# A change to a kernel

A Trainium2 kernel in raw Bass. Each change is traced through the code before it is run; then its result is given, and at the end why.

## The inputs

From the reference program:

~~~python
D_MODEL = 1024
BATCH = 1
SEQ = 1024
DEPTH = 2
CHUNK = 64
N_META = 16
S5_WIDTH = D_MODEL // 2
S5_GROUP = 16
S5_GROUPS = S5_WIDTH // S5_GROUP
S5_STATE = 64
S5_DT_MIN = 1e-3
S5_DT_MAX = 1e-1
DA_HEADS = 4
DA_HEAD_DIM = 64
DA_WIDTH = DA_HEADS * 2 * DA_HEAD_DIM
Q_BLOCK = 128
D_RNN = 1280
LRU_BLOCKS = 10
LRU_BLOCK_W = D_RNN // LRU_BLOCKS
CONV_WIDTH = 4
LRU_C = 8.0
N_GROUPS = 4
EXPERTS_PER_GROUP = 8
N_EXPERTS = N_GROUPS * EXPERTS_PER_GROUP
TOP_K_FINE = 2
D_EXPERT = 512
EXPERT_BLOCK = 128
ALPHA = (2 * DEPTH) ** 0.25
BETA = (8 * DEPTH) ** -0.25
LN_EPS = 1e-5
NEG_INF = -1e30
kernel_name = "hybrid_s5_diffattn_rglru_hmoe_block"
F32 = jnp.float32
~~~

The reference program's inputs, by name, type and shape:

~~~text
x: float32 [1, 1024, 1024]
meta: float32 [16, 1024]
l0_ln1_g: float32 [1024]
l0_ln1_b: float32 [1024]
l0_w_in: float32 [1024, 2048]
l0_s5_lambda_re: float32 [32, 64]
l0_s5_lambda_im: float32 [32, 64]
l0_s5_log_dt: float32 [32]
l0_s5_b_re: float32 [32, 64, 16]
l0_s5_b_im: float32 [32, 64, 16]
l0_s5_c_re: float32 [32, 16, 64]
l0_s5_c_im: float32 [32, 16, 64]
l0_s5_d: float32 [512]
l0_s5_w_glu: float32 [512, 512]
l0_s5_b_glu: float32 [512]
l0_da_lq1: float32 [64]
l0_da_lk1: float32 [64]
l0_da_lq2: float32 [64]
l0_da_lk2: float32 [64]
l0_da_subln_g: float32 [128]
l0_w_out: float32 [1024, 1024]
l0_ln2_g: float32 [1024]
l0_ln2_b: float32 [1024]
l0_moe_w_coarse: float32 [1024, 4]
l0_moe_b_coarse: float32 [4]
l0_moe_w_fine: float32 [4, 1024, 8]
l0_moe_b_fine: float32 [4, 8]
l0_moe_w_gate: float32 [32, 1024, 512]
l0_moe_w_up: float32 [32, 1024, 512]
l0_moe_w_down: float32 [32, 512, 1024]
l1_ln1_g: float32 [1024]
l1_ln1_b: float32 [1024]
l1_w_in: float32 [1024, 2560]
l1_conv_w: float32 [4, 1280]
l1_conv_b: float32 [1280]
l1_lru_w_a: float32 [10, 128, 128]
l1_lru_b_a: float32 [1280]
l1_lru_w_x: float32 [10, 128, 128]
l1_lru_b_x: float32 [1280]
l1_lru_lambda: float32 [1280]
l1_w_out: float32 [1280, 1024]
l1_ln2_g: float32 [1024]
l1_ln2_b: float32 [1024]
l1_moe_w_coarse: float32 [1024, 4]
l1_moe_b_coarse: float32 [4]
l1_moe_w_fine: float32 [4, 1024, 8]
l1_moe_b_fine: float32 [4, 8]
l1_moe_w_gate: float32 [32, 1024, 512]
l1_moe_w_up: float32 [32, 1024, 512]
l1_moe_w_down: float32 [32, 512, 1024]
~~~

## The kernel

This version passes the check below. Parts that the changes do not touch are left out, as marked.

~~~python
from contextlib import ExitStack
import numpy as np
import concourse.bass as bass
from concourse import mybir
P = 128
F32 = mybir.dt.float32
I32 = mybir.dt.int32
U32 = mybir.dt.uint32
ALU = mybir.AluOpType
ACT = mybir.ActivationFunctionType
AX_X = mybir.AxisListType.X
ds = bass.ds
D = 1024
KD = D // P
N_META = 16
SEQ = 1024
T = N_META + SEQ
TILES = [(0, N_META)] + [(N_META + P * i, P) for i in range(SEQ // P)]
NT = len(TILES)
# ... lines 20 to 25 left out
HEADS = 4
HEAD_DIM = 64
LAM_INIT = 0.2
NEG = -1e30
# ... lines 30 to 43 left out
class Place:
    def __init__(self, nc, start):
        self.nc, self.at = nc, start
    def __call__(self, name, shape, dt=F32):
        self.at = (self.at + 31) // 32 * 32
        t = self.nc.alloc_sbuf_tensor_at(name, [P] + shape, dt, offset=self.at)
        self.at += int(np.prod(shape)) * 4
        assert self.at <= self.nc.sbuf_usable_end, (name, self.at)
        return t
class Order:
    def __init__(self, eng, sem):
        self.eng, self.sem, self.base, self.k = eng, sem, 0, 0
    def __call__(self, ins, wait=True):
# ... lines 57 to 63 left out
        self.outer, self.per = self.base + self.k, per
# ... lines 65 to 70 left out
def make_constants(nc, K):
    made = K.sem("identity_made")
    with nc.Block() as block:
        @block.gpsimd
        def _(pool):
            pool.memset(K.ident[:], 0.0).then_inc(made, 1)
            pool.wait_ge(made, 1)
            pool.affine_select(out=K.ident[:], in_=K.ident[:], compare_op=ALU.not_equal, fill=1.0, base=0,
                               pattern=[[-1, P]], channel_multiplier=1).then_inc(made, 1)
            pool.wait_ge(made, 2)
def s5_and_projections(nc, K, A):
    yT, qT, kT, v_rows = K.yT, K.qT, K.kT, K.v_rows
# ... lines 83 to 93 left out
    at = Place(nc, K.free_loop)
    u = at("s5_u", [S5_PAIRS, STEPS])
    loop_at = at.at
    X = [[at(f"s5_x{b}{c}", [4, 2, WIN + 1]) for c in range(2)] for b in range(2)]
    tv, tg = ([at(f"s5_t{x}{i}", [2, 2, WIN]) for i in range(2)] for x in "vg")
    loop_end = at.at
    gate = Place(nc, loop_at)("glu_gate", [4, T])
    tokens = [Place(nc, loop_at + 16640 + 4096 * i)(f"v_tokens{i}", [KD, P]) for i in range(2)]
    CA, Mt = at("s5_ca", [S5_PAIRS, LEAP + 1, 2, 32]), at("s5_m", [S5_PAIRS, LEAP, 32])
    hT = at("hT", [KD, LEAP, STEPS])
# ... lines 104 to 109 stand in the diff
    c_rows = [pre(f"s5_c_rows{c}", [4, 2, 64]) for c in range(2)]
    small = {n: pre("s5_" + n, [S5_PAIRS]) for n in (
        "dt", "lr", "xr", "ph", "n", "r", "rc", "mag", "nr", "den", "b")}
    S = lambda n: small[n][:]
# ... lines 114 to 117 left out
    assert pre.at <= loop_end
    sem = lambda n: K.sem("s5_" + n)
    (cleared, small_loaded, b_loaded, c_loaded, bias_loaded, lam_rows_ready, lam_turned, lam_ready, dt_ready, x_ready, mag_ready,
     angle_ready, sin_ready, f_ready, x_turned, hT_low, hT_high, c_turned, ca_cleared, m_cleared, w_cleared, c_ready, ca_ready) = map(sem, (
        "cleared", "small_loaded", "b_loaded", "c_loaded", "bias_loaded", "lam_rows_ready", "lam_turned", "lam_ready", "dt_ready",
# ... lines 123 to 132 stand in the diff
    w_in = A["l0_w_in"].rearrange("(k p) c -> p k c", p=P)
    NC, N_U, N_QK = len(CHUNKS), S5_PAIRS, 2 * HEADS * LEAP
# ... lines 135 to 156 left out
    with ExitStack() as ctx:
        psum = lambda n: ctx.enter_context(nc.psum_tensor(n, [P, 512], F32))
        pa, py = [psum(f"s5_pa{i}") for i in range(2)], [psum(f"s5_py{i}") for i in range(2)]
        pb_all = ctx.enter_context(nc.psum_tensor("s5_pb", [P, 4, 512], F32))
        pb = [pb_all[:, i, :] for i in range(4)]
        block = ctx.enter_context(nc.Block())
        @block.sync
        def _(sp):
            for i in range(NT):
                src = meta if i == 0 else x[P * (i - 1):P * i, :]
                sp.dma_start(rows_of(i), src).then_inc(x_loaded[i], 16)
            sp.dma_start(ring[0][:], w_in[:, :, 0:512]).then_inc(w_loaded[0], 16)
            with nc.allow_non_contiguous_dma(reason="small parameters"):
                for t, n in ((b_re, "l0_s5_b_re"), (b_im, "l0_s5_b_im")):
                    sp.dma_start(t[:], A[n].rearrange("(s two) p h -> (two p) s h", two=2)).then_inc(b_loaded, 16)
                for c, n in enumerate(("l0_s5_c_re", "l0_s5_c_im")):
                    for two in range(2):
                        sp.dma_start(c_rows[c][:, :, two, :], A[n].rearrange("(t j) h p -> (j h) t p", j=8)).then_inc(c_loaded, 16)
                sp.dma_start(b_glu[:], A["l0_s5_b_glu"].rearrange("(t p) -> p t", p=P)).then_inc(bias_loaded, 16)
            sp.dma_start(ring[1][:], w_in[:, :, 512:1024]).then_inc(w_loaded[1], 16)
            sp.wait_ge(a_ready, N_U)
            sp.dma_start(ring[0][:], w_in[:, :, 1024:1536]).then_inc(w_loaded[2], 16)
            sp.wait_ge(a_ready, N_U + N_QK // 2)
# ... lines 180 to 185 stand in the diff
            pe.transpose(pa[0][:, 0:P], lam_rows[:], K.ident[:]).then_inc(lam_turned, 1)
            for i, (t0, m) in enumerate(TILES):
# ... lines 188 to 203 left out
            pe.wait_ge(lam_ready, 1)
# ... lines 205 to 305 left out
        def _(act):
# ... lines 307 to 328 left out
            def copy_c():
                act.wait_ge(c_turned, 1)
                act.wait_ge(ca_cleared, 1)
                for c in range(2):
                    for two in range(2):
                        rows = slice(64 * two, 64 * two + 64)
# ... lines 335 to 347 left out
            def lags(_):
                act.wait_ge(m_cleared, 1)
                for q in range(4):
                    act.wait_ge(lag_ready, q + 1)
                    lag = py[q % 2][:].rearrange("p (s d h) -> p s d h", s=4, d=LEAP)
                    for r in range(LEAP):
                        rows = slice(32 * r, 32 * r + 32)
# ... lines 355 to 390 left out
        def _(dve):
# ... lines 392 to 460 left out
            for two in range(2):
                rows = slice(64 * two, 64 * two + 64)
# ... lines 463 to 490 left out
            for st in range(S5_STEPS):
# ... lines 492 to 507 left out
                for w in range(2):
# ... lines 509 to 518 left out
                    if w == 0:
# ... lines 520 to 525 left out
                        do(tt(G[0][:, :, 1, 0], carry[:, 0, :], carry[:, 1, :], ALU.subtract), wait=False)
                        do(tt(G[1][:, :, 1, 0], carry[:, 2, :], carry[:, 3, :], ALU.add))
            def gather_tokens(i):
                t0, m = TILES[i]
                if i == 0:
                    dve.wait_ge(y_ready, 4 * LEAP)
                    dve.wait_ge(h_ready, S5_STEPS)
                if i >= 2:
                    dve.wait_ge(a_ready, N_U + N_QK + i - 1)
                dve.tensor_copy(tokens[i % 2][:, :, 0:m].rearrange("p k (c j) -> p k j c", j=LEAP), hT[:, :, :, t0 // LEAP:(t0 + m) // LEAP]).then_inc(tokens_ready, 1)
            for i in range(6):
                gather_tokens(i)
            for j, (o, c) in enumerate(CHUNKS):
                if 6 + j < NT:
                    gather_tokens(6 + j)
# ... lines 541 to 546 stand in the diff
            tt = pool.tensor_tensor
            pool.memset(CA[:], 0.0).then_inc(ca_cleared, 1)
            pool.memset(Mt[:], 0.0).then_inc(m_cleared, 1)
# ... lines 550 to 559 left out
            for two in range(2):
                rows = slice(64 * two, 64 * two + 64)
                tt(w_state[rows, 1, :, :, 16 * two:16 * two + 16], by_state(g1)[rows], by_state(g2)[rows], ALU.add).then_inc(w_im_ready, 1)
# ... lines 563 to 573 left out
            pool.sem_inc(ca_ready, 1)
            for st in range(S5_STEPS):
                b, p0 = (st // 2) % 2, 2 * (st % 2)
                G = [X[b][c][:, p0:p0 + 2, :, 0:WIN] for c in range(2)]
                cj, sj = (t[:, 2 * st:2 * st + 2, 0:WIN].unsqueeze(2).to_broadcast([P, 2, 2, WIN]) for t in (cs, sn))
                pool.wait_ge(g_ready, st + 1)
                do(tt(tg[0][:], G[1], sj, ALU.mult), wait=False)
                do(tt(tg[1][:], G[0], sj, ALU.mult))
                do(tt(G[0], G[0], cj, ALU.mult), wait=False)
                do(tt(G[1], G[1], cj, ALU.mult))
# ... lines 584 to 589 stand in the diff
    K.free_da = at.at
    PROBS, LAG = 3, 2
# ... lines 592 to 612 stand in the diff
    groups = [-(-(qi + 1) // PER) for _, qi in units]
    first_group = [sum(groups[:u]) for u in range(U + 1)]
    tails = [sum(qi == NT - 1 for _, qi in units[:u]) for u in range(U + 1)]
    with ExitStack() as ctx:
# ... lines 617 to 667 stand in the diff
                        for c in range(2):
# ... lines 669 to 674 stand in the diff
                n = first_group[u] + j
                if j == 0:
                    pe.wait_ge(w_ready, u + 1)
                if n:
                    pe.wait_ge((turned_a, turned_v)[(n - 1) % 2], (n - 1) // 2 + 1)
                for kt in range(PER * j, min(PER * j + PER, qi + 1)):
                    k0, kk = TILES[kt]
                    last = pe.transpose(tp[0:kk, kt % PER, 0:m], w[u % 2][0:m, k0:k0 + kk], K.ident[0:m, 0:m])
                last.then_inc(turned, 1)
            def weigh(u, j):
                hd, qi = units[u]
                m = TILES[qi][1]
                n = first_group[u] + j
# ... lines 688 to 695 stand in the diff
                if j == groups[u] - 1:
                    last.then_inc(o_ready, 1)
# ... lines 698 to 703 stand in the diff
                    if 0 <= u - LAG < U and j < groups[u - LAG]:
                        weigh(u - LAG, j)
            for i in range(NT):
                q0, m = TILES[i]
                pe.wait_ge(on_ready, i + 1)
                if i >= 2:
                    pe.wait_ge(oT_copied, i - 1)
                for h in range(HEADS):
                    last = pe.transpose(S[i % 2][:, P * h:P * h + m], o_sb[0:m, i, P * h:P * h + P], K.ident[0:m, 0:m])
                last.then_inc(oT_ready, 1)
        def copies(eng, op, u, parity, done):
            qi = units[u][1]
            m = TILES[qi][1]
            for j in range(groups[u]):
# ... lines 718 to 720 left out
                eng.wait_ge(turned, n + 1)
                if u >= 2:
                    eng.wait_ge(o_ready, u - 1)
                k0, k1 = PER * j, min(PER * j + PER, qi + 1)
                whole = [k for k in range(k0, k1) if TILES[k][1] == P]
                if k0 == 0:
                    ins = op(wT[u % 2][0:N_META, 0, 0:m], tp[0:N_META, 0, 0:m])
                    if not whole:
                        ins.then_inc(done, 1)
                if whole:
# ... lines 731 to 750 stand in the diff
                act.wait_ge(o_ready, u + 1)
                act.mul(o_sb[0:m, qi, P * hd:P * hd + P], po[0:m, :], r[0:m, u % 4, 0:1]).then_inc(o_copied, 1)
            for u in range(-1, U + LAG):
                if u + 1 < U:
                    exps(u + 1, 0)
                if 0 <= u - LAG + 1 < U:
                    copies(act, act.copy, u - LAG + 1, 0, turned_a)
                if u + 1 < U:
                    exps(u + 1, 1)
                if 0 <= u - LAG < U:
# ... lines 761 to 767 stand in the diff
                act.mul(K.daT[:, :, q0:q0 + m], S[i % 2][:, 0:512].rearrange("p (h q) -> p h q", h=HEADS)[:, :, 0:m], g[:, 0:1]).then_inc(oT_copied, 1)
        @block.vector
        def _(dve):
# ... lines 771 to 807 stand in the diff
                do(dve.reciprocal(ru, lu))
                do(dve.scalar_tensor_tensor(out=nl[0:m, u % 2:u % 2 + 1], in0=lu[:, 0:1], scalar=nlam[0:m, :], in1=ru[:, 1:2], op0=ALU.mult, op1=ALU.mult))
                if u >= 2:
                    dve.wait_ge(turned, first_group[u - 1])
                dve.scalar_tensor_tensor(out=w[u % 2][0:m, 0:n], in0=prob[1][0:m, 0:n], scalar=nl[0:m, u % 2:u % 2 + 1], in1=prob[0][0:m, 0:n],
                                         op0=ALU.mult, op1=ALU.add).then_inc(w_ready, 1)
            def square(u):
                hd, qi = units[u]
                m = TILES[qi][1]
                dve.wait_ge(o_copied, u + 1)
                if u >= 2:
                    dve.wait_ge(squared, u - 1)
                o = o_sb[0:m, qi, P * hd:P * hd + P]
                dve.tensor_tensor_reduce(sq[0:m, u % 2, :], o, o, 1.0, 0.0, ALU.mult, ALU.add, ss[0:m, qi, hd:hd + 1]).then_inc(squared, 1)
            for u in range(-1, U + LAG + 1):
# ... lines 823 to 828 stand in the diff
                    copies(dve, dve.tensor_copy, u - LAG + 1, 1, turned_v)
                if 0 <= u - LAG - 1 < U:
                    square(u - LAG - 1)
            dve.wait_ge(squared, U)
            dve.tensor_scalar(ss[:], ss[:], 1.0 / P, LN_EPS, ALU.mult, ALU.add).then_inc(ms_ready, 1)
            dve.wait_ge(sd_ready, 1)
            do(dve.reciprocal(rs[:], rs[:]))
            for i in range(NT):
                v = o_sb[:, i, :].rearrange("p (h e) -> p h e", h=HEADS)
                dve.tensor_tensor(v, v, bc(rs[:, i, :], P), ALU.mult).then_inc(on_ready, 1)
            dve.wait_ge(on_ready, NT)
def load_rows(eng, buf, source, i, sem):
    m = TILES[i][1]
    eng.dma_start(buf[0:m, :], source(i)).then_inc(sem, 16)
class Norm:
    def __init__(self, nc, K, name, at, first=0):
        self.K, self.nc, self.first = K, nc, first
        self.st, self.mv, self.ve, self.sd = (at(f"{name}_{n}", [w]) for n, w in (
            ("stats", 12), ("mean_var", 2), ("var_eps", 1), ("dev", 1)))
        self.rs = at(name + "_rec_dev", [2])
        self.gain, self.bias = at(name + "_gain", [D]), at(name + "_bias", [D])
        self.var_ready, self.dev_ready, self.scales_ready, self.gained, self.scaled, self.h_ready, self.params = (
            K.sem(f"{name}_{n}") for n in ("var_ready", "dev_ready", "scales_ready", "gained", "scaled", "h_ready", "params"))
# ... lines 852 to 854 left out
    def vector(self, dve, do, i, read=None):
# ... lines 856 to 891 left out
def load_w_out(sp, K, layer):
    w, loaded = K.w_out[layer], K.w_out_loaded[layer]
# ... lines 894 to 896 left out
class Projection:
    def __init__(self, nc, K, A, layer, slices, at, residual, first, po, pt, pl):
        L = f"l{layer}"
        self.nc, self.K, self.A, self.layer, self.slices, self.residual, self.first = nc, K, A, layer, slices, residual, first
        self.n = NT - first
        self.po, self.pt, self.pl = po, pt, pl
# ... lines 903 to 909 left out
        sem = lambda n: K.sem(f"{L}_out_{n}")
        self.w_out, self.w_loaded = K.w_out[layer], K.w_out_loaded[layer]
        self.r_loaded, self.res_loaded = sem("r_loaded"), [sem("res_loaded0"), sem("res_loaded1")]
        self.o_ready, self.z_done, self.order, self.turned, self.zT_ready, self.lg_ready, self.lg_done, self.consts, self.wg_ready, self.sums_ready = map(sem, (
            "o_ready", "z_done", "order", "turned", "zT_ready", "lg_ready", "lg_done", "consts", "wg_ready", "sums_ready"))
        self.stored = nc.alloc_semaphore(f"{L}_h1_stored")
        K.h1_stored = self.stored, 16 * self.n
    def short(self, j):
        return TILES[self.first + j][1] <= 32
    def sync(self, sp):
        A, L, K = self.A, f"l{self.layer}", self.K
# ... lines 921 to 937 left out
        A, L, wr, rb = self.A, f"l{self.layer}", self.wr, self.rb
        with self.nc.allow_non_contiguous_dma(reason="router weights"):
# ... lines 940 to 947 left out
    def tensor(self, pe, last_slice=None):
        K, ns, po, pt, pl, n, first = self.K, len(self.slices), self.po, self.pt, self.pl, self.n, self.first
# ... lines 950 to 1025 left out
    def vector(self, dve):
        K, norm, n, first = self.K, self.norm, self.n, self.first
        do = Order(dve, self.order)
        do(dve.memset(K.logits[:, 0, :], 0.0))
        def rows(j):
# ... lines 1031 to 1053 left out
        def logits(j):
            i = first + j
            m, rs = TILES[i][1], norm.rs[:, i % 2:i % 2 + 1]
# ... lines 1057 to 1085 left out
def project_and_norm(nc, K, A, layer, slices, at, residual):
    L = f"l{layer}"
    with ExitStack() as ctx:
        po = [[ctx.enter_context(nc.psum_tensor(f"{L}_po{b}{h}", [P, 512], F32)) for h in range(2)] for b in range(2)]
        pt = [ctx.enter_context(nc.psum_tensor(f"{L}_pt{h}", [P, 4, P], F32)) for h in range(2)]
        pl = [ctx.enter_context(nc.psum_tensor(f"{L}_pl{b}", [P, 512], F32)) for b in range(2)]
        project = Projection(nc, K, A, layer, slices, at, residual, 0, po, pt, pl)
        block = ctx.enter_context(nc.Block())
        @block.sync
        def _(sp):
            project.sync(sp)
        @block.tensor
        def _(pe):
            project.tensor(pe)
        @block.scalar
        def _(act):
            project.scalar(act)
        @block.vector
        def _(dve):
            project.vector(dve)
        @block.gpsimd
        def _(pool):
            project.gpsimd(pool)
HALF = 64
N_BIG, N_PAIRED = 6, 10
# ... lines 1111 to 1116 left out
FIRST_SMALL = FIRST_REST + PAIRS + PAIRS % 2
# ... lines 1118 to 1121 left out
UNITS, EARLY_UNITS, HEAD_UNITS = 10, 6, 5
# ... lines 1123 to 1125 left out
        self.kind, self.ranks, self.column, self.rows, self.x, self.at = kind, ranks, column, rows, x, at
        self.big = kind == "big"
def work_items():
# ... lines 1129 to 1131 left out
    small = lambda r: Item("half", [r], FIRST_SMALL + r - N_BIG - N_PAIRED, P, (FIRST_SMALL + r - N_BIG - N_PAIRED) // 2, HALF * (r % 2))
# ... lines 1133 to 1147 left out
        self.x_order, self.units, self.rounds, self.last = [], [], [], {}
# ... lines 1149 to 1175 left out
def expert_buffers(nc, K, layer):
    L = f"l{layer}"
    at = Place(nc, K.base)
    E = K.E = Kept(nc)
# ... lines 1180 to 1183 left out
    E.loaded = [nc.alloc_semaphore(f"{L}_unit_loaded{i}") for i in range(UNITS)]
# ... lines 1185 to 1199 left out
        at = Place(nc, start)
# ... lines 1201 to 1203 left out
        self.before, self.ones, self.valid, self.part = n("before", [P]), n("ones", [P]), n("valid", [NT]), n("part", [1])
# ... lines 1205 to 1210 left out
        kw = dict(allow_small_or_imprecise_dtypes=True)
# ... lines 1212 to 1241 left out
        do(stt(out=t1, in0=s30, scalar=-32.0, in1=t1, op0=ALU.mult, op1=ALU.add), wait=False)
# ... lines 1243 to 1246 left out
        do(tt(cap, t1, x, ALU.add), wait=False)
# ... lines 1248 to 1250 left out
        do(stt(out=y, in0=p, scalar=2.0 * HALF, in1=y, op0=ALU.mult, op1=ALU.add))
        do(stt(out=base0, in0=s16, scalar=float(HALF * (FIRST_SMALL - N_BIG - N_PAIRED - step)), in1=y, op0=ALU.mult, op1=ALU.add))
        do(ts(y, p, -float(FIRST_TWIN), 0.0, ALU.add, ALU.max))
        do(stt(out=base0, in0=y, scalar=-32.0, in1=base0, op0=ALU.mult, op1=ALU.add), wait=False)
        do(ts(z, p, 32.0, float(HALF * FIRST_REST - 32 * N_BIG - HALF * SHARED_REST - 32), ALU.mult, ALU.add))
        do(tt(z, z, s6, ALU.mult))
        do(stt(out=z, in0=s1, scalar=float(HALF * (SHARED_REST - OWN_REST)), in1=z, op0=ALU.mult, op1=ALU.add))
        do(stt(out=z, in0=s2, scalar=32.0, in1=z, op0=ALU.mult, op1=ALU.add))
# ... lines 1259 to 1262 left out
def route(nc, K, layer):
    L = f"l{layer}"
    expert_buffers(nc, K, layer)
    C = K.route_constants
    at = Place(nc, C.free)
# ... lines 1268 to 1270 left out
    top = [n("top1", [NT]), n("top2", [NT])]
# ... lines 1272 to 1283 left out
    sem = lambda x: K.sem(f"{L}_rt_{x}")
# ... lines 1285 to 1294 left out
        block = ctx.enter_context(nc.Block())
# ... lines 1296 to 1298 left out
        def _(sp):
            sp.wait_ge(ranked, 1)
            for u, (r, kind) in enumerate(work_items().units[:HEAD_UNITS]):
                load_unit(sp, K.E, u, kind, rank_register(sp, K, r), K.E.loaded[u])
            sp.wait_ge(*K.h1_stored)
        @block.scalar
        def _(act):
            act.wait_ge(exp_in, 1)
            act.activation(dif[:], dif[:], ACT.Exp).then_inc(exp_done, 1)
            act.wait_ge(exp_in, 2)
            act.activation(e2[:], e2[:], ACT.Exp).then_inc(exp_done, 1)
        @block.tensor
        def _(pe):
            pe.wait_ge(m_ready, 1)
            by_expert = Ms[:].rearrange("p e i -> p (e i)")
            for i in range(NT):
                last = pe.matmul(p_count[0:NE, 0:NE], Ms[:, :, i], C.ones[:, 0:NE], start=i == 0, stop=i == NT - 1)
            last.then_inc(count_ready, 1)
            pe.matmul(p_total[:, 0:NT * NE], C.ones[:], by_expert, start=True, stop=True).then_inc(cum_ready, 1)
            pe.matmul(p_before[:, 0:NT * NE], C.before[:], by_expert, start=True, stop=True).then_inc(cum_ready, 1)
            pe.wait_ge(q_ready, 1)
            pe.transpose(p_q[0:NE, 0:NE], Q[0:NE, :], K.ident[0:NE, 0:NE]).then_inc(q_turned, 1)
            pe.matmul(p_expert[:, 0:NE], C.expert[0:NE, :], Q[0:NE, :], start=True, stop=True).then_inc(q_turned, 1)
            pe.wait_ge(qt_ready, 1)
            for j in range(C.TABLES):
                last = pe.matmul(p_tables[:, NE * j:NE * j + NE], C.tables[0:NE, j, :], QT[0:NE, :], start=True, stop=True)
            last.then_inc(tables_ready, 1)
            pe.wait_ge(over_ready, 1)
            pe.matmul(p_q[:, 0:NOVER], ovb[0:NOVER, :], K.ident[0:NOVER, 0:NOVER], start=True, stop=True).then_inc(over_turned, 1)
            for k in range(2):
                pe.wait_ge(r_ready, k + 1)
                for i in range(NT):
                    last = pe.matmul(ptab[:].rearrange("p a b -> p (a b)"), Pm[k][:, i, :], R[k][:, i, :, :].rearrange("p a b -> p (a b)"),
                                     start=k == 0 and i == 0, stop=k == 1 and i == NT - 1)
                last.then_inc(r_used, 1)
# ... lines 1334 to 1434 left out
def experts_and_combine(nc, K, A, layer):
    L = f"l{layer}"
    E = K.E
    at = Place(nc, E.free)
    n = lambda name, shape, dt=F32: at(f"{L}_ex_{name}", shape, dt)
    K.ex = ex = {}
# ... lines 1441 to 1455 left out
    sem = lambda x: K.sem(f"{L}_main_{x}")
    pair = lambda x: [sem(x + "0"), sem(x + "1")]
    gathered, scattered = map(pair, ("gathered", "scattered"))
    x_turned, xT_a, xT_v, g_ready, u_ready, silu_done, hid_done, h_turned, hT_ready, ya_ready, yv_ready, y_a, y_v, paced = map(sem, (
        "x_turned", "xT_a", "xT_v", "g_ready", "u_ready", "silu_done", "hid_done", "h_turned", "hT_ready", "ya_ready", "yv_ready",
        "y_a", "y_v", "paced"))
# ... lines 1462 to 1465 left out
        px, py = [psum(f"px{i}", [P, 4, P]) for i in range(2)], [psum(f"py{i}", [P, 512]) for i in range(2)]
# ... lines 1467 to 1469 left out
        block = ctx.enter_context(nc.Block())
        @block.sync
        def _(sp):
            for u in range(HEAD_UNITS, 3 * NE):
                r, kind = W.units[u]
                e = rank_register(sp, K, r)
                if u == HEAD_UNITS:
                    sp.wait_ge(gathered[0], 16)
                if u >= UNITS:
                    r_was, kind_was = W.units[u - UNITS]
                    i = W.last[r_was]
                    if kind_was == GATE:
                        sp.wait_ge(g_ready, i + 1)
                    elif kind_was == UP:
                        sp.wait_ge(u_ready, i + 1)
                    elif by_dve[i]:
                        sp.wait_ge(yv_ready, dves[i + 1])
                    else:
                        sp.wait_ge(ya_ready, acts[i + 1])
                load_unit(sp, E, u, kind, e, E.loaded[u % UNITS])
            sp.wait_ge(ya_ready, acts[N])
            sp.wait_ge(yv_ready, dves[N])
            over.sync(sp)
            combine.sync(sp)
# ... lines 1494 to 1639 left out
        def _(act):
            copy_x(act, act.copy, 0, 0, xT_a)
            for m, r in enumerate(rounds):
                i, d = r.i, r.down
                if r.kind == GATE:
                    act.wait_ge(g_ready, i + 1)
                    if i >= 3:
                        act.wait_ge(hid_done, i - 2)
                    act.activation(sil[i % 3][:, 0:width(i)], pgu[m % 3][:, 0:width(i)], ACT.Silu).then_inc(silu_done, 1)
                for xn in r.xs:
                    copy_x(act, act.copy, 0, xn, xT_a)
                if d is not None and by_act[d]:
                    act.wait_ge(ya_ready, acts[d + 1])
                    if d >= 2:
                        act.wait_ge(scattered[d % 2], 16 * (d // 2))
                    act.mul(yb[d % 2][:, 0:512], py[0][:], gate_of(d)).then_inc(y_a, 1)
            over.scalar(act)
            combine.scalar(act)
        @block.vector
        def _(dve):
            for i in range(2):
                dve.memset(xb[i][:], 0.0).then_inc(xb_cleared, 1)
            copy_x(dve, dve.tensor_copy, 1, 0, xT_v)
            for m, r in enumerate(rounds):
                i, d = r.i, r.down
                if r.kind == UP:
                    dve.wait_ge(u_ready, i + 1)
                    dve.wait_ge(silu_done, i + 1)
                    if i >= 2:
                        dve.wait_ge(h_turned, i - 1)
                    dve.tensor_tensor(hid[i % 2][:, 0:width(i)], sil[i % 3][:, 0:width(i)], pgu[m % 3][:, 0:width(i)], ALU.mult).then_inc(hid_done, 1)
                if r.turn is not None:
                    dve.wait_ge(h_turned, r.turn + 1)
                    chunks = 4 if items[r.turn].big else 2
                    dve.tensor_copy(hT[:, 0:chunks, :], ph[:, 0:chunks, :]).then_inc(hT_ready, 1)
                for xn in r.xs:
                    copy_x(dve, dve.tensor_copy, 1, xn, xT_v)
                if d is not None and by_dve[d]:
                    dve.wait_ge(yv_ready, dves[d + 1])
                    if d >= 2:
                        dve.wait_ge(scattered[d % 2], 16 * (d // 2))
                    at_ = 512 if items[d].big else 0
                    dve.tensor_scalar(yb[d % 2][:, at_:at_ + 512], py[1][:], gate_of(d), None, ALU.mult).then_inc(y_v, 1)
            over.vector(dve)
            combine.vector(dve)
class OverBlocks:
    def __init__(self, nc, K, layer, ex, banks, at):
        L = f"l{layer}"
        self.K, self.E, self.ex = K, K.E, ex
        n = lambda name, shape, dt=F32: at(f"{L}_ov_{name}", shape, dt)
        self.gi, self.ri, self.gate_col = ([n(f"{x}{i}", [1], d) for i in range(2)] for x, d in (("gi", U32), ("ri", U32), ("gate_col", F32)))
        sem = lambda x: K.sem(f"{L}_over_{x}")
        pair = lambda x: [sem(x + "0"), sem(x + "1")]
        self.loaded = [pair(x) for x in ("g_loaded", "u_loaded", "d_loaded")]
# ... lines 1694 to 1698 left out
        self.pg, self.pu, self.ph, self.py, self.px = banks
# ... lines 1700 to 1727 left out
        K, xb, yb = self.K, self.ex["xb"], self.ex["yb"]
# ... lines 1729 to 1747 left out
        K, E, xb, xT, hid, hT = self.K, self.E, self.ex["xb"], self.ex["xT"], self.ex["hid"], self.ex["hT"]
        pg, pu, ph, py, px = self.pg, self.pu, self.ph, self.py, self.px
# ... lines 1750 to 1798 left out
class Combining:
    BUFFERS = 4
    def __init__(self, nc, K, A, layer, rows_done, ps, pt):
        L = f"l{layer}"
        self.K, self.A, self.L, self.last_layer = K, A, L, layer == DEPTH - 1
        self.first = 1 if self.last_layer else 0
        self.n = NT - self.first
        at = Place(nc, K.base)
        K.hT = None if self.last_layer else at("h2T", [KD, T])
# ... lines 1808 to 1810 left out
        sem = lambda n: K.sem(f"{L}_cb_{n}")
        self.rows_done = rows_done
        self.loaded = [sem(f"loaded{i}") for i in range(self.BUFFERS)]
        self.y_summed, self.z_done, self.order, self.turned, self.hT_ready, self.stored = map(sem, (
            "y_summed", "z_done", "order", "turned", "hT_ready", "stored"))
        self.ps, self.pt = ps, pt
    def sync(self, sp):
        K, B, norm = self.K, self.BUFFERS, self.norm
# ... lines 1819 to 1845 left out
        K, norm, first, n = self.K, self.norm, self.first, self.n
        do = Order(dve, self.order)
# ... lines 1848 to 1865 left out
        K, n, first, B = self.K, self.n, self.first, self.BUFFERS
# ... lines 1867 to 1898 left out
class RgLru:
    def __init__(self, nc, K, A):
        at = Place(nc, K.free_hT)
        self.A = A
# ... lines 1903 to 1913 left out
        self.loaded, self.w_loaded = nc.alloc_semaphore("lru_loaded"), [nc.alloc_semaphore(f"lru_w_loaded{i}") for i in range(2)]
# ... lines 1915 to 1917 left out
        with self.nc.allow_non_contiguous_dma(reason="columns of a block"):
# ... lines 1919 to 1923 left out
        with self.nc.allow_non_contiguous_dma(reason="parameters by channel"):
# ... lines 1925 to 1928 left out
def rglru_and_project(nc, K, A):
# ... lines 1930 to 1934 left out
    sem = lambda n: K.sem("lru_" + n)
    w_loaded = R.w_loaded
    (order, z_exp, z_in, rec_ready, rec_copied, gate_ready, gelu_done, xc_ready, ga_ready, sig_done, at_done, v_ready, s_done, y_done) = map(sem, (
        "order", "z_exp", "z_in", "rec_ready", "rec_copied", "gate_ready", "gelu_done", "xc_ready", "ga_ready", "sig_done",
        "at_done", "v_ready", "s_done", "y_done"))
    NC, NG = len(CHUNKS), len(GATE_CHUNKS)
    rows1 = lambda i: K.h2_dram[TILES[i][0]:TILES[i][0] + TILES[i][1], :]
    with ExitStack() as ctx:
        bank = lambda name: ctx.enter_context(nc.psum_tensor(f"lru_{name}", [P, 512], F32))
# ... lines 1944 to 1948 left out
        block = ctx.enter_context(nc.Block())
        @block.sync
        def _(sp):
            load_w_out(sp, K, 1)
            with sp.Fori(1, NB // 2) as i:
                for par in range(2):
                    sp.wait_ge(gate_ready, (2 * i + par - 1) * NG)
                    R.load_weights(sp, 2 * i + par, par)
            sp.wait_ge(gate_ready, NG * NB)
            project.sync(sp)
# ... lines 1959 to 1983 left out
        def _(pe):
            with pe.Fori(0, NB // 2) as i:
                for par in range(2):
                    products(pe, i, 2 * i + par, par)
            pe.wait_ge(rec_copied, 1 + NC * NB)
            project.tensor(pe, (y_done, 1 + NB))
# ... lines 1990 to 2008 left out
        def _(act):
            for counted in (rec_copied, gelu_done, sig_done):
                act.sem_inc(counted, 1)
            act.wait_ge(z_in, 1)
            act.activation(m1[:], m1[:], ACT.Exp, scale=-1.0).then_inc(z_exp, 1)
            with act.Fori(0, NB // 2) as i:
                for par in range(2):
                    acts(act, 2 * i + par, par)
            project.scalar(act)
# ... lines 2018 to 2040 left out
        def _(dve):
# ... lines 2042 to 2072 left out
        def _(pool):
            pool.wait_ge(gate_ready, NG * NB)
            project.gpsimd(pool)
# ... lines 2076 to 2083 left out
class Kept:
    def __init__(self, nc):
        self.nc, self.sems = nc, []
    def sem(self, name):
# ... lines 2088 to 2093 left out
def hybrid_block_kernel(nc, A, out):
    K = Kept(nc)
    K.A = A
    K.out = out.rearrange("a b d -> (a b) d")
    scratch = lambda n, rows: nc.dram_tensor(n, [rows, D], F32, kind="Internal").ap()
    K.h1_dram, K.h2_dram, K.y_dram = scratch("h1_rows", T), scratch("h2_rows", T), scratch("expert_rows", 2 * T)
    at = Place(nc, nc.sbuf_base)
    K.ident, K.logits = at("ident", [P]), at("logits", [NT, 36])
    K.tok_idx, K.half_row, K.gates = at("tok_idx", [NCOL], U32), at("half_row", [NCOL], U32), at("gates", [NCOL])
    K.x_idx, K.big_row, K.big_gate = at("x_idx", [MAIN // 2], U32), at("big_row", [N_BIG], U32), at("big_gate", [N_BIG])
    K.rank_expert, K.over = at("rank_expert", [NE], I32), at("over", [NOVER + 1], I32)
    K.base = at.at
    K.route_constants = RouteConstants(nc, K.base + EARLY_UNITS * KD * F * 4)
    H_BYTES = NT * D * 4
# ... lines 2108 to 2113 stand in the diff
    at = Place(nc, K.base)
    K.yT = at("yT", [4, T])
# ... lines 2116 to 2121 stand in the diff
    K.end_phase()
    attention(nc, K, A)
# ... lines 2124 to 2126 left out
    slices = [K.yT[:, k, :] for k in range(4)] + [K.daT[:, k, :] for k in range(HEADS)]
# ... lines 2128 to 2153 left out
~~~

## The check

Each version is built for the chip and then run in the instruction-level simulator with its race detector on. The run must end, and the outputs must be finite and agree with the reference within bounds. A version can fail by a data race, a semaphore race, a deadlock, NaN or inf, wrong values, a read of memory that it has not written, or a refusal by the build. The simulator fills memory that was never written with NaN and refuses most reads of bytes that still belong to an earlier tile. The race detector takes semaphore waits and drains, with what follows from them, as order. Queue order serves between TensorE's matmuls and transposes, except in the row-tile case below; on another engine it does not order a compute instruction's write after an earlier compute instruction's read, whatever the distance. It also counts as data races, when nothing orders them, two engines on one PSUM bank and 32-partition quadrant, reads included; two matmuls from different row tiles of one tiling mode into one bank and quadrant; and two Pool instructions in which different Q7 cores both read or both write the same 16 partitions, the cores being counted from each operand's start partition. A wait on an engine's compute instruction covers its earlier compute instructions. Most reads of SBUF or PSUM bytes last written under another tensor's name are refused, padding included.

## Change 1, to the kernel above

~~~diff
--- before.py
+++ after.py
@@ -104,6 +104,7 @@
     ring = [at(f"w_in{i}", [KD, 512]) for i in range(2)]
     w_glu, b_glu = ring[0], at("b_glu", [4])
     m4, carry, dd = at("s5_m4", [S5_PAIRS]), at("s5_carry", [4, 2]), at("s5_dd", [S5_PAIRS, 32])
+    assert at.at <= K.late_at
     pre = Place(nc, loop_at)
     lam_rows, lam, dt2 = pre("s5_lam_rows", [P]), pre("s5_lam", [P]), pre("s5_dt2", [2])
     b_re, b_im = pre("s5_bre", [S5_PAIRS, 16]), pre("s5_bim", [S5_PAIRS, 16])
@@ -123,10 +124,10 @@
         "x_ready", "mag_ready", "angle_ready", "sin_ready", "f_ready", "x_turned", "hT_low", "hT_high", "c_turned", "ca_cleared",
         "m_cleared", "w_cleared", "c_ready", "ca_ready"))
     (a_ready, a_copied, w_re_ready, w_im_ready, w_turned, w_copied, dd_ready, lag_ready, lag_copied, bu_ready, bu_used, g_ready,
-     h_ready, y_ready, y_copied, glu_ready, sig_done, out_done, tokens_ready, dve_order, pool_order) = map(sem, (
+     h_ready, y_ready, y_copied, glu_ready, sig_done, out_done, tokens_ready, dve_order, pool_order, lq_loaded, dots_done, hide_made) = map(sem, (
         "a_ready", "a_copied", "w_re_ready", "w_im_ready", "w_turned", "w_copied", "dd_ready", "lag_ready", "lag_copied",
         "bu_ready", "bu_used", "g_ready", "h_ready", "y_ready", "y_copied", "glu_ready", "sig_done", "out_done", "tokens_ready", "dve_order",
-        "pool_order"))
+        "pool_order", "lq_loaded", "dots_done", "hide_made"))
     x_loaded = [sem(f"x_loaded{i}") for i in range(NT)]
     w_loaded = [sem(f"w_loaded{i}") for i in range(5)]
     x, meta = A["x"].rearrange("a b d -> (a b) d"), A["meta"]
@@ -180,6 +181,10 @@
             sp.dma_start(ring[1][:], w_in[:, :, 1536:2048]).then_inc(w_loaded[3], 16)
             sp.wait_ge(a_ready, N_U + N_QK)
             sp.dma_start(w_glu[:, 0:4, :], A["l0_s5_w_glu"].rearrange("(k p) c -> p k c", p=P)).then_inc(w_loaded[4], 16)
+            with nc.allow_non_contiguous_dma(reason="small parameters"):
+                for i, n in enumerate(("lq1", "lk1", "lq2", "lk2")):
+                    sp.dma_start(K.lq[i][:], A["l0_da_" + n].rearrange("(a d) -> a d", a=1).to_broadcast([P, HEAD_DIM])).then_inc(lq_loaded, 16)
+                sp.dma_start(K.subln[:], A["l0_da_subln_g"].rearrange("(p a) -> p a", a=1)).then_inc(lq_loaded, 16)
         @block.tensor
         def _(pe):
             pe.wait_ge(lam_rows_ready, 1)
@@ -541,6 +546,12 @@
                 dve.wait_ge(sig_done, 4 * (j + 1))
                 tt(yT[:, :, o:o + c], yT[:, :, o:o + c], gate[:, :, o:o + c], ALU.mult).then_inc(out_done, 1)
             dve.wait_ge(out_done, NC)
+            dve.wait_ge(lq_loaded, 80)
+            dve.tensor_tensor_reduce(K.lprod[:], K.lq[0][:], K.lq[1][:], 1.0, 0.0, ALU.mult, ALU.add, K.ldot[:, 0:1]).then_inc(dots_done, 1)
+            dve.wait_ge(dots_done, 1)
+            dve.tensor_tensor_reduce(K.lprod[:], K.lq[2][:], K.lq[3][:], 1.0, 0.0, ALU.mult, ALU.add, K.ldot[:, 1:2]).then_inc(dots_done, 1)
+            dve.tensor_scalar(K.subln[:], K.subln[:], 1.0 - LAM_INIT, None, ALU.mult).then_inc(dots_done, 1)
+            dve.wait_ge(dots_done, 3)
         @block.gpsimd
         def _(pool):
             do = Order(pool, pool_order)
@@ -584,6 +595,12 @@
                 do(tt(G[0], G[0], tg[0][:], ALU.subtract), wait=False)
                 do(tt(G[1], G[1], tg[1][:], ALU.add))
                 pool.sem_inc(h_ready, 1)
+            pool.memset(K.hide[:], 0.0).then_inc(hide_made, 1)
+            pool.memset(K.ones[:], 1.0).then_inc(hide_made, 1)
+            pool.wait_ge(hide_made, 2)
+            for c in range(2):
+                pool.memset(K.hide[64 * c:64 * c + 1, 0:64], -NEG).then_inc(hide_made, 1)
+            pool.wait_ge(hide_made, 4)
 def attention(nc, K, A):
     at, top = Place(nc, K.free_loop), Place(nc, K.h_at)
     K.daT = at("daT", [HEADS, T])
@@ -592,21 +609,21 @@
     probs = [[at(f"prob{b}{c}", [T]) for c in range(2)] for b in range(PROBS)]
     w = [top(f"w_rows{i}", [T]) for i in range(2)]
     wT = [at(f"w_cols{i}", [NT, P]) for i in range(2)]
-    tail_sb, mx2 = at("scores_tail_sb", [2, N_META]), at("row_min2", [2])
+    tail_sb, tail_mn, main_mn = at("scores_meta", [HEADS, 2, N_META]), at("row_min_meta", [2 * HEADS]), at("row_min_main", [1])
     l2 = at("row_sum2", [2, 2, 2])
     mn, l, r, nl = at("row_min", [4]), at("row_sum", [PROBS, 2]), at("row_rec", [4, 2]), at("row_nl", [2])
-    hide, ones = at("hide", [P]), at("ones64", [64])
-    lq = [at(f"lq{i}", [HEAD_DIM]) for i in range(4)]
-    ldot, lexp, nlam, prod = at("ldot", [2]), at("lexp", [2]), at("nlam", [1]), at("lprod", [HEAD_DIM])
-    sq, ss, rs, g = at("o_sq", [2, P]), at("o_ss", [NT, HEADS]), at("o_rs", [NT, HEADS]), at("subln", [1])
+    hide, ones, ldot, g = K.hide, K.ones, K.ldot, K.subln
+    lexp, nlam = at("lexp", [2]), at("nlam", [1])
+    sq, ss, rs = at("o_sq", [2, P]), at("o_ss", [NT, HEADS]), at("o_rs", [NT, HEADS])
     assert at.at <= K.w_out0_at
     o_sb = top("o_rows", [NT, 512])
+    assert top.at <= K.late_at
     sem = lambda n: K.sem("da_" + n)
-    (loaded, hide_made, lam_ready, lexp_done, s_ready, mn_ready, exp_done, w_ready, turned, turned_a, turned_v, o_ready, o_copied,
+    (lexp_done, s_ready, mn_ready, exp_done, w_ready, turned, turned_a, turned_v, o_ready, o_copied,
      squared, dve_order, tail_done, tail_made) = map(sem, (
-        "loaded", "hide_made", "lam_ready", "lexp_done", "s_ready", "mn_ready", "exp_done", "w_ready", "turned", "turned_a",
+        "lexp_done", "s_ready", "mn_ready", "exp_done", "w_ready", "turned", "turned_a",
         "turned_v", "o_ready", "o_copied", "squared", "dve_order", "tail_done", "tail_made"))
-    ms_ready, sd_ready, on_ready, oT_ready, oT_copied, g_ready = map(sem, ("ms_ready", "sd_ready", "on_ready", "oT_ready", "oT_copied", "g_ready"))
+    ms_ready, sd_ready, on_ready, oT_ready, oT_copied = map(sem, ("ms_ready", "sd_ready", "on_ready", "oT_ready", "oT_copied"))
     WIDE, PER = 1024, 4
     units = [(hd, qi) for hd in range(HEADS - 1) for qi in range(NT)] + [(HEADS - 1, qi) for qi in reversed(range(NT))]
     U = len(units)
@@ -617,51 +634,30 @@
         S = [ctx.enter_context(nc.psum_tensor(f"scores{i}", [P, WIDE], F32)) for i in range(3)]
         tp = ctx.enter_context(nc.psum_tensor("turned_w", [P, PER, P], F32))
         out_bank = ctx.enter_context(nc.psum_tensor("weighed", [P, 512], F32))
-        po, tail = out_bank[:, 0:P], out_bank[:, P:P + 2 * N_META].rearrange("p (c n) -> p c n", c=2)
+        po, tail = out_bank[:, 0:P], out_bank[:, P:2 * P].rearrange("p (h c n) -> p h c n", h=HEADS, c=2)
         block = ctx.enter_context(nc.Block())
         @block.sync
         def _(sp):
-            with nc.allow_non_contiguous_dma(reason="small parameters"):
-                for i, n in enumerate(("lq1", "lk1", "lq2", "lk2")):
-                    sp.dma_start(lq[i][:], A["l0_da_" + n].rearrange("(a d) -> a d", a=1).to_broadcast([P, HEAD_DIM])).then_inc(loaded, 16)
-                sp.dma_start(g[:], A["l0_da_subln_g"].rearrange("(p a) -> p a", a=1)).then_inc(loaded, 16)
             load_w_out(sp, K, 0)
-        @block.gpsimd
-        def _(pool):
-            pool.memset(hide[:], 0.0).then_inc(hide_made, 1)
-            pool.memset(ones[:], 1.0).then_inc(hide_made, 1)
-            pool.wait_ge(hide_made, 2)
-            for c in range(2):
-                pool.memset(hide[64 * c:64 * c + 1, 0:64], -NEG).then_inc(hide_made, 1)
-            pool.wait_ge(hide_made, 4)
+        rows = [slice(64 * c, 64 * c + 64) for c in range(2)]
         def cuts(u):
             q0, m = TILES[units[u][1]]
             n = q0 + m
-            ends = list(range(0, n, 512)) + [n]
-            return q0, m, n, list(zip(ends, ends[1:]))
+            skip = N_META if n > WIDE else 0
+            return q0, m, n, skip
         @block.tensor
         def _(pe):
-            pe.wait_ge(hide_made, 4)
             def scores(u):
                 hd, qi = units[u]
-                q0, m, n, parts = cuts(u)
+                q0, m, n, skip = cuts(u)
                 if u:
                     pe.wait_ge(exp_done, 2 * u - 1)
-                if n > WIDE and u > LAG + 1:
-                    pe.wait_ge(o_copied, u - LAG - 1)
-                rows = [slice(64 * c, 64 * c + 64) for c in range(2)]
-                if n > WIDE:
+                ends = list(range(0, n - skip, 512)) + [n - skip]
+                for a, b in reversed(list(zip(ends, ends[1:]))):
+                    place = lambda c, a, b: S[(2 * u + c) % 3][0:m, a:b]
+                    lo = max(a, n - skip - 64) if qi else b
                     for c in range(2):
-                        pe.matmul(tail[0:m, c, :], K.qT[rows[c], hd, q0:q0 + m], K.kT[rows[c], hd, WIDE:n], start=True, stop=False)
-                        pe.matmul(tail[0:m, c, :], hide[rows[c], 0:m], ones[rows[c], 0:n - WIDE], start=False, stop=True).then_inc(tail_made, 1)
-                        pe.wait_ge(tail_made, 2 * tails[u] + c + 1)
-                for a, b in reversed(parts):
-                    if a >= WIDE:
-                        continue
-                    place = lambda c, a, b: S[(2 * u + c) % 3][0:m, a:b]
-                    lo = max(a, n - 64) if qi else b
-                    for c in range(2):
-                        last = pe.matmul(place(c, a, b), K.qT[rows[c], hd, q0:q0 + m], K.kT[rows[c], hd, a:b], start=True, stop=lo >= b)
+                        last = pe.matmul(place(c, a, b), K.qT[rows[c], hd, q0:q0 + m], K.kT[rows[c], hd, skip + a:skip + b], start=True, stop=lo >= b)
                         if lo >= b and a == 0:
                             last.then_inc(s_ready, 1)
                     if lo < b:
@@ -669,6 +665,11 @@
                             last = pe.matmul(place(c, lo, b), hide[rows[c], 0:m], ones[rows[c], 0:b - lo], start=False, stop=True)
                             if a == 0:
                                 last.then_inc(s_ready, 1)
+            def meta_scores():
+                q0, m = TILES[NT - 1]
+                for hd in range(HEADS):
+                    for c in range(2):
+                        pe.matmul(tail[0:m, hd, c, :], K.qT[rows[c], hd, q0:q0 + m], K.kT[rows[c], hd, 0:N_META], start=True, stop=True).then_inc(tail_made, 1)
             def turn(u, j):
                 hd, qi = units[u]
                 q0, m = TILES[qi]
@@ -688,8 +689,8 @@
                 pe.wait_ge((turned_a, turned_v)[n % 2], n // 2 + 1)
                 if j == 0 and u:
                     pe.wait_ge(o_copied, u)
-                if j == 0 and tails[min(u + LAG + 2, U)]:
-                    pe.wait_ge(tail_done, tails[min(u + LAG + 2, U)])
+                if j == 0 and u == 0:
+                    pe.wait_ge(tail_done, 1)
                 for kt in range(PER * j, min(PER * j + PER, qi + 1)):
                     kk = TILES[kt][1]
                     last = pe.matmul(po[0:m, :], wT[u % 2][0:kk, kt, 0:m], K.v_rows[0:kk, kt, P * hd:P * hd + P], start=kt == 0, stop=kt == qi)
@@ -698,6 +699,8 @@
             for u in range(-1, U + LAG):
                 if u + 1 < U:
                     scores(u + 1)
+                if u == -1:
+                    meta_scores()
                 for j in range(max(groups)):
                     if 0 <= u - LAG + 1 < U and j < groups[u - LAG + 1]:
                         turn(u - LAG + 1, j)
@@ -731,20 +734,20 @@
                     op(wT[u % 2][:, whole[0]:k1, 0:m], tp[:, whole[0] - k0:k1 - k0, 0:m]).then_inc(done, 1)
         @block.scalar
         def _(act):
-            act.wait_ge(lam_ready, 2)
             act.activation(lexp[:], ldot[:], ACT.Exp).then_inc(lexp_done, 1)
             def exps(u, c):
-                q0, m, n, _ = cuts(u)
+                q0, m, n, skip = cuts(u)
                 x = 2 * u + c
                 if u >= PROBS and c == 0:
                     act.wait_ge(w_ready, u - PROBS + 1)
                 act.wait_ge(mn_ready, x + 1)
                 s, prob, kw = S[x % 3], probs[u % PROBS][c], dict(bias=mn[0:m, x % 4:x % 4 + 1], scale=-1.0)
-                if n <= WIDE:
+                if not skip:
                     act.activation(prob[0:m, 0:n], s[0:m, 0:n], ACT.Exp, accum_out=l[0:m, u % PROBS, c:c + 1], **kw).then_inc(exp_done, 1)
                 else:
-                    act.activation(prob[0:m, 0:WIDE], s[0:m, :], ACT.Exp, accum_out=l2[0:m, tails[u] % 2, c, 0:1], **kw)
-                    act.activation(prob[0:m, WIDE:n], tail_sb[0:m, c, :], ACT.Exp, accum_out=l2[0:m, tails[u] % 2, c, 1:2], **kw).then_inc(exp_done, 1)
+                    hd = units[u][0]
+                    act.activation(prob[0:m, 0:skip], tail_sb[0:m, hd, c, :], ACT.Exp, accum_out=l2[0:m, tails[u] % 2, c, 0:1], **kw)
+                    act.activation(prob[0:m, skip:n], s[0:m, 0:n - skip], ACT.Exp, accum_out=l2[0:m, tails[u] % 2, c, 1:2], **kw).then_inc(exp_done, 1)
             def out(u):
                 hd, qi = units[u]
                 m = TILES[qi][1]
@@ -761,7 +764,6 @@
                     out(u - LAG)
             act.wait_ge(ms_ready, 1)
             act.activation(rs[:], ss[:], ACT.Sqrt).then_inc(sd_ready, 1)
-            act.wait_ge(g_ready, 1)
             for i in range(NT):
                 q0, m = TILES[i]
                 act.wait_ge(oT_ready, i + 1)
@@ -771,37 +773,35 @@
             do = Order(dve, dve_order)
             do(dve.memset(ss[:], 0.0), wait=False)
             do(dve.memset(o_sb[:, 0, :], 0.0))
-            dve.wait_ge(loaded, 80)
-            dve.tensor_tensor_reduce(prod[:], lq[0][:], lq[1][:], 1.0, 0.0, ALU.mult, ALU.add, ldot[:, 0:1]).then_inc(lam_ready, 1)
-            dve.wait_ge(lam_ready, 1)
-            dve.tensor_tensor_reduce(prod[:], lq[2][:], lq[3][:], 1.0, 0.0, ALU.mult, ALU.add, ldot[:, 1:2]).then_inc(lam_ready, 1)
-            dve.tensor_scalar(g[:], g[:], 1.0 - LAM_INIT, None, ALU.mult).then_inc(g_ready, 1)
-            dve.wait_ge(lexp_done, 1)
-            do(dve.tensor_tensor(nlam[:], lexp[:, 1:2], lexp[:, 0:1], ALU.subtract))
-            do(dve.tensor_scalar(nlam[:], nlam[:], -LAM_INIT, None, ALU.add))
+            def meta_minima():
+                dve.wait_ge(tail_made, 2 * HEADS)
+                do(dve.tensor_copy(tail_sb[:], tail))
+                do(dve.tensor_reduce(tail_mn[:], tail_sb[:].rearrange("p h c n -> p (h c) n"), AX_X, ALU.min), wait=False)
+                dve.sem_inc(tail_done, 1)
+            def difference():
+                dve.wait_ge(lexp_done, 1)
+                do(dve.tensor_tensor(nlam[:], lexp[:, 1:2], lexp[:, 0:1], ALU.subtract))
+                do(dve.tensor_scalar(nlam[:], nlam[:], -LAM_INIT, None, ALU.add))
             def minimum(u, c):
-                q0, m, n, _ = cuts(u)
+                q0, m, n, skip = cuts(u)
                 x = 2 * u + c
                 s = S[x % 3]
                 dve.wait_ge(s_ready, x + 1)
                 if x >= 4:
                     dve.wait_ge(exp_done, x - 3)
-                if n <= WIDE:
-                    dve.tensor_reduce(mn[0:m, x % 4:x % 4 + 1], s[0:m, 0:n], AX_X, ALU.min).then_inc(mn_ready, 1)
+                lowest = mn[0:m, x % 4:x % 4 + 1]
+                if not skip:
+                    dve.tensor_reduce(lowest, s[0:m, 0:n], AX_X, ALU.min).then_inc(mn_ready, 1)
                 else:
-                    if c == 0:
-                        dve.wait_ge(w_ready, max(u - 1, 0))
-                        dve.tensor_copy(tail_sb[0:m, :, :], tail[0:m, :, :]).then_inc(tail_done, 1)
-                        dve.wait_ge(tail_done, tails[u] + 1)
-                    do(dve.tensor_reduce(mx2[0:m, 0:1], s[0:m, :], AX_X, ALU.min), wait=False)
-                    do(dve.tensor_reduce(mx2[0:m, 1:2], tail_sb[0:m, c, :], AX_X, ALU.min))
-                    dve.tensor_reduce(mn[0:m, x % 4:x % 4 + 1], mx2[0:m, :], AX_X, ALU.min).then_inc(mn_ready, 1)
+                    y = 2 * units[u][0] + c
+                    do(dve.tensor_reduce(main_mn[0:m, :], s[0:m, 0:n - skip], AX_X, ALU.min))
+                    dve.tensor_tensor(lowest, main_mn[0:m, :], tail_mn[0:m, y:y + 1], ALU.min).then_inc(mn_ready, 1)
                     dve.wait_ge(mn_ready, x + 1)
             def combine(u):
-                q0, m, n, _ = cuts(u)
+                q0, m, n, skip = cuts(u)
                 dve.wait_ge(exp_done, 2 * u + 2)
                 prob, lu, ru = probs[u % PROBS], l[0:m, u % PROBS, :], r[0:m, u % 4, :]
-                if n > WIDE:
+                if skip:
                     do(dve.tensor_reduce(lu, l2[0:m, tails[u] % 2, :, :], AX_X, ALU.add))
                 if u >= 4:
                     dve.wait_ge(o_copied, u - 3)
@@ -823,6 +823,9 @@
                 if u + 1 < U:
                     minimum(u + 1, 0)
                     minimum(u + 1, 1)
+                if u == -1:
+                    meta_minima()
+                    difference()
                 if 0 <= u < U:
                     combine(u)
                 if 0 <= u - LAG + 1 < U:
@@ -2108,6 +2111,7 @@
     K.h_at = (nc.sbuf_usable_end - H_BYTES) // 32 * 32
     K.H = nc.alloc_sbuf_tensor_at("H", [P, NT, D], F32, offset=K.h_at)
     W_BYTES = [KD * D * 4, NB * D * 4]
+    K.late_at = nc.sbuf_usable_end - 2624
     K.w_out0_at, K.w_out1_at = ((K.h_at - w) // 32 * 32 for w in W_BYTES)
     K.w_out = [Place(nc, K.w_out0_at)("w_out0", [KD, D]), Place(nc, K.w_out1_at)("w_out1", [NB, D])]
     K.w_out_loaded = [nc.alloc_semaphore(f"w_out{i}_loaded") for i in range(2)]
@@ -2116,6 +2120,9 @@
     K.free_yT = at.at
     K.qT, K.kT, K.v_rows = at("qT", [HEADS, T]), at("kT", [HEADS, T]), at("v_rows", [NT, 512])
     K.free_loop = at.at
+    late = Place(nc, K.late_at)
+    K.lq, K.lprod, K.ldot = [late(f"lq{i}", [HEAD_DIM]) for i in range(4)], late("lprod", [HEAD_DIM]), late("ldot", [2])
+    K.subln, K.hide, K.ones = late("subln", [1]), late("hide", [P]), late("ones64", [64])
     make_constants(nc, K)
     K.end_phase()
     s5_and_projections(nc, K, A)
~~~

### Trace

1. The diff, in order.
 - s5: `assert at.at <= K.late_at`.
 - s5: new semaphores `lq_loaded`, `dots_done`, `hide_made`.
 - s5 sync: five small DMAs into `K.lq`, `K.subln`.
 - s5 vector: two dot products into `K.ldot`, and the scaling of `K.subln`.
 - s5 gpsimd: memsets of `K.hide` and `K.ones`.
 - attention buffers: `tail_sb` becomes [4, 2, 16]; `tail_mn`, `main_mn` are new; small parameters alias the K tensors; `assert top.at <= K.late_at`.
 - PSUM: `tail` is columns 128 to 255 of `out_bank`, as (h, c, n).
 - sync and gpsimd work leaves the attention block; `cuts` returns `skip`.
 - tensor: `scores` loses the tail branch; `meta_scores` is added; `weigh` waits for `tail_done` 1 only at u = 0.
 - scalar: `lam_ready` and `g_ready` waits go; the long row is split 16 + 1024.
 - vector: `meta_minima`, `difference`, a changed `minimum`, and `combine` testing `skip`.
 - top level: `K.late_at` and the late tensors.

2. Late space. Four `lq` at 256 bytes reach 1024, `lprod` 1280, `ldot` 1288, `subln` from 1312 to 1316, `hide` from 1344 to 1856, `ones64` 2112. Up to 31 bytes of alignment keeps this below 2624. In attention, `top` holds 2 x 4160 + 18432 = 26752 bytes. H starts 36864 bytes before the end (plus rounding), so 34240 remain below `late_at`. It fits.

3. Does the s5 assert hold? With LEAP 4, STEPS 260 and WIN 130, values implied by the views but defined in unprinted lines: yT, qT, kT, v_rows 68352; u 16640; X and temporaries 25088; CA and Mt 28672; hT 33280; rings 32768; b_glu, m4, carry, dd 32 + 64 + 32 + 2048. The sum is 206976. With 208 KiB usable, `late_at` is 210368, leaving 3392 for the base. `ident` and `logits` take 1824, `rank_expert` 128; the NCOL, MAIN and NOVER tables have sizes in unprinted lines. A refusal is not shown by the printed lines, though the margin is thin.

4. Who writes the late bytes before attention reads them? The five DMAs reach 5 x 16 = 80, matching `dve.wait_ge(lq_loaded, 80)`. The first dot product increments `dots_done` to 1, and a wait for 1 precedes the reuse of `lprod`. The second dot product and the scale bring it to 3, and DVE waits for 3. Pool waits for `hide_made` 2 before the one-row memsets, then for 4. DVE and Pool therefore wait in their own queues before the s5 block ends, DVE for the five DMAs too, and attention runs as a later block. The names match. `w_out0` ends at `h_at`, below the late area. This closes, with the block boundary's own code not printed.

5. Do the removed scalar waits matter? `act.activation(lexp[:], ldot[:], ...)` reads `ldot`, complete by `dots_done` 3 in the earlier block. `g_ready` guarded `subln`, scaled there too. Closed.

6. The long row. For qi = 8, q0 = 912, m = 128, n = 1040, skip = 16. `ends` is 0, 512, 1024. Part (512, 1024) has lo = max(512, 960) = 960, so the hide matmul covers keys 976 to 1039, the last 64. Part (0, 512) has lo = 960 >= 512, so it closes its own group. For qi = 7, n = 912 and skip is 0. The c = 0 and c = 1 matmuls go to `S[(2u + c) % 3]`, separate two-bank tensors: at u = 0 S[0] and S[1], at u = 1 S[2] and S[0], the latter after `exp_done` 1; at u = 35 x = 70 and 71, S[1] and S[2]. Within one c both matmuls keep one row range. Values and banks agree here.

7. `meta_scores`, called once after `scores(0)`. It issues eight matmuls into `tail[0:m, hd, c, :]` with m = 128. For hd = 0, c = 0 the operands are `K.qT[rows[0], ...]` and `K.kT[rows[0], ...]`, partitions 0 to 63, output columns 128 to 143. For c = 1 they start at partition 64, output columns 144 to 159. The last trip, hd = 3, c = 1, writes columns 240 to 255. All eight outputs lie in the single `weighed` bank, all four quadrants.

8. Does anything order c = 0 before c = 1? Each matmul has `.then_inc(tail_made, 1)`, but PE never waits on `tail_made` in the new code. The removed block had `pe.wait_ge(tail_made, 2 * tails[u] + c + 1)` after each c, and that went with it. The contraction is 64 rows, and the row tile follows from the operands' start partition, 0 or 64, so consecutive matmuls come from different row tiles of one mode. The Trainium skill's PSUM page says two TensorE writes from different row tiles of one tiling mode into one bank and quadrant are left to software to separate and raise a collision, disjoint columns being no help. Queue order is not accepted across these row tiles. Seven adjacent pairs are exposed, the first at hd = 0.

9. Could DVE's `wait_ge(tail_made, 2 * HEADS)` cover it? It waits for all 8 before the copy, so it orders the reader, not the writers among themselves. The race in step 8 stays.

10. The remaining places. `tail_done` is incremented by a queue-level `sem_inc` after a reduce without a wait, but that reduce reads `tail_sb`; the PSUM copy had its own `do` wait, so po at u = 0 is safe. `difference` then waits on its own instructions, covering `tail_mn` before unit 8. `main_mn` is reused only after `mn_ready` x + 1. `scores(1)` needs `exp_done` 1, which needs `mn_ready` 1 from `minimum(0, 0)`, placed before `meta_minima`; no cycle. PE's wait for `tail_done` 1 at u = 0 comes after `meta_scores`.

11. Weighing. The thin space margin is possible but unshown. The row-tile pair in `meta_scores` is met on every schedule, as nothing stands between the matmuls on PE. The forecast is a data race on the `weighed` bank.

Verdict before the run: it fails with a data race (chance of passing: 4 in 100).

### Result

The version failed with a data race.

~~~text
PsumBankConflict: PSUM bank conflict (core 0): PE WRITE(weighed) and the earlier PE WRITE(weighed) both use PSUM bank 7, partitions 0-31, and nothing orders them: the earlier instruction is PE instruction #1444 and engine PE is only synchronized with PE instructions through #1441. PSUM collision: two Tensor Engine matmuls from different row tiles (stationary operands at SBUF partitions 0 and 64, tiling mode 64x128) write the same PSUM bank quadrant (partitions 0-127 and 0-127) without ordering. The PE array runs different row tiles of one tiling mode concurrently; on trn2 this is NRT error 1004 (PSUM_COLLISION) at 4 or more fp32 columns per matmul and silently wrong sums at 1-2 columns.
Prior Instruction I-2774 :  PE Matmult out=[dt.float32@weighed_set+128:[[512, 128], [1, 16]]] in=[dt.float32@kT_80_set:[[4160, 64], [1, 16]], dt.float32@qT_79_set+912:[[4160, 64], [1, 128]]] start_tensor_calc=True stop_tensor_calc=True tile_size=(64, 128) tile_position=(0, 0)  update:S[da_tail_made]++1
Current Instruction I-2775 :  PE Matmult out=[dt.float32@weighed_set+144:[[512, 128], [1, 16]]] in=[dt.float32@kT_80_set+266240:[[4160, 64], [1, 16]], dt.float32@qT_79_set+267152:[[4160, 64], [1, 128]]] start_tensor_calc=True stop_tensor_calc=True tile_size=(64, 128) tile_position=(64, 0)  update:S[da_tail_made]++1
~~~

## Trying a fix

Step 8 found this fault: I-2774 (start partition 0, columns from 128) and I-2775 (partition 64, columns from 144) are the hd = 0 matmuls of `meta_scores`, both writing `weighed`. Grouping by c leaves one change of row tile, where PE must wait for the first four increments.

~~~diff
--- before.py
+++ after.py
@@ -668,6 +668,8 @@
             def meta_scores():
                 q0, m = TILES[NT - 1]
-                for hd in range(HEADS):
-                    for c in range(2):
+                for c in range(2):
+                    if c:
+                        pe.wait_ge(tail_made, HEADS)
+                    for hd in range(HEADS):
                         pe.matmul(tail[0:m, hd, c, :], K.qT[rows[c], hd, q0:q0 + m], K.kT[rows[c], hd, 0:N_META], start=True, stop=True).then_inc(tail_made, 1)
             def turn(u, j):
~~~

Four matmuls on partitions 0 to 63 raise `tail_made` to 4 before any on 64 to 127; inside each group the row tile is one, so queue order serves. Columns and the total of 8 stay, so the wait of DVE still holds. No cycle arises, since the counted matmuls precede the wait. The remaining risk is a hidden later fault, in the late space or the minima; none shows in the printed lines. Chance of passing: 88 in 100.

The patched version passed the check.

The run confirms that one wait at the single change of row tile suffices for the detector, and that the space and the minima pass; the patched version was not run on a chip. It cures the fault. The last c = 0 matmul and the first c = 1 matmul must be ordered because they come from different row tiles of one tiling mode and share the bank and its quadrants. The patch gives up only the overlap of the two row tiles there, and keeps the early meta scores.

## Why change 1 failed

The deciding rule stands on the Trainium skill's PSUM page: queue order does not separate matmuls from different row tiles of one tiling mode that write one bank and quadrant, and disjoint columns do not help. An increment on each matmul orders nothing on PE unless PE waits for it or for something that follows from it. Before the change, `pe.wait_ge(tail_made, 2 * tails[u] + c + 1)` after each c did so. On a chip the 16 columns per matmul are above the four from which the page gives error 1004.

The trace in hindsight. Steps 7 and 8 decided it and hold: the columns recount correctly, and step 8 names the deleted wait, the two row tiles and the first pair. The space sums 206976, 3392 and 26752 recount correctly. Step 3 rested on left-out table sizes and on values implied for LEAP, STEPS and WIN; that doubt is settled, since the failing version already built. Step 4 leaned on unprinted block-boundary code; the run of the patched version raised nothing there.

To carry over. When a change merges or moves matmuls whose operands start at different partitions (here 0 and 64), list each one's PSUM bank and quadrants, and check that matmuls from different row tiles of one tiling mode that share a bank and quadrant have between them a PE wait that covers the earlier one, or an explicit PE drain, above all where the removed block held such a wait.
